# A change to a kernel

A Trainium2 kernel in Tile for eight cores. Each change is traced through the code before it is run; then its result is given, and at the end why.

## The inputs

From the reference program:

~~~python
D_MODEL = 2048
BATCH = 1
SEQ = 256
DEPTH = 1
H_A = 8
KV_A = 2
HPG_A = H_A // KV_A
HD_A = 128
L_CMP = 32
STRIDE_CMP = 16
L_SEL = 64
N_SEL = 8
WIN_A = 512
H_B = 8
KV_B = 2
HPG_B = H_B // KV_B
HD_B = 64
WIN_B = 128
H_C = 4
HD_C = 128
BLK_C = 256
TOPK_C = 3
Q_BLOCK = 128
GATHER_CHUNK = 64
N_GROUPS = 4
EXP_PER_GROUP = 8
N_EXPERTS = N_GROUPS * EXP_PER_GROUP
D_EXPERT = 256
TOPK_EXPERT = 2
LN_EPS = 1e-5
NEG_INF = -1e30
Q_A_W = H_A * HD_A
KV_A_W = 3 * 2 * KV_A * HD_A
GATE_A_W = 3 * H_A
Q_B_W = H_B * HD_B
KV_B_W = KV_B * HD_B
C_W = H_C * HD_C
MERGE_W = 3 * D_MODEL
IN_WIDTHS = (Q_A_W, KV_A_W, GATE_A_W, Q_B_W, KV_B_W, KV_B_W, C_W, C_W, C_W, MERGE_W)
D_IN = sum(IN_WIDTHS)
kernel_name = 'hybrid_nsa_swa_moba_hmoe'
~~~

The reference program's inputs, by name, type and shape, before any split over the cores:

~~~text
x: bfloat16 [1, 256, 2048]
w_in: bfloat16 [1, 2048, 11032]
nsa_cmp_pos: bfloat16 [1, 2, 32, 128]
nsa_cmp_w: bfloat16 [1, 2, 32, 128, 128]
sink_b: bfloat16 [1, 8]
w_br_a: bfloat16 [1, 1024, 2048]
w_br_b: bfloat16 [1, 512, 2048]
w_br_c: bfloat16 [1, 512, 2048]
w_out: bfloat16 [1, 2048, 2048]
ln1_g: bfloat16 [1, 2048]
ln1_b: bfloat16 [1, 2048]
w_group: bfloat16 [1, 2048, 4]
b_group: bfloat16 [1, 4]
w_router: bfloat16 [1, 2048, 32]
b_router: bfloat16 [1, 32]
w_gate: bfloat16 [1, 32, 2048, 256]
w_up: bfloat16 [1, 32, 2048, 256]
w_down: bfloat16 [1, 32, 256, 2048]
ln2_g: bfloat16 [1, 2048]
ln2_b: bfloat16 [1, 2048]
~~~

## The kernel

This version passes the check below. Parts that the changes do not touch are left out, as marked.

~~~python
import contextlib
import numpy as np
import ml_dtypes
from concourse import mybir
import concourse.bass as bass
BF = mybir.dt.bfloat16
F32 = mybir.dt.float32
ACT = mybir.ActivationFunctionType
ALU = mybir.AluOpType
AX = mybir.AxisListType
ds = bass.ds
CORES = ("core_a", "core_b", "hbm")
G8 = [list(range(8))]
ALPHA = 2.0 ** 0.25
EPS = 1e-5
NEG = -1e30
CAP = 64
WBUFS = 12
INF = 4
ENGS = [mybir.EngineType.PE, mybir.EngineType.Activation, mybir.EngineType.DVE, mybir.EngineType.Pool, mybir.EngineType.SP]
def input_shard_spec():
    return {
        "w_br_a": (None, None, CORES),
        "w_br_b": (None, None, CORES),
        "w_br_c": (None, None, CORES),
        "w_out": (None, CORES, None),
        "w_gate": (None, CORES, None, None),
        "w_up": (None, CORES, None, None),
        "w_down": (None, CORES, None, None),
    }
def _rows_table():
    return np.repeat(np.eye(4), 32, 1).astype(np.float32).astype(ml_dtypes.bfloat16)
def _index_table():
    out = np.zeros((8, 16), np.int32)
    out[:, 0] = [1536, 1792, 2048, 2304, 1024, 1280, 768, 3096]
    out[:, 1] = [2584, 2968, 0, 384, 3352, 3736, 4120, 4504]
    out[:, 2] = [2 + 16, 2 + 16, 2 + 16, 3 + 16, 3 + 16, 3 + 16, 12, 13]
    for pid in range(8):
        for r in range(8):
            m3 = 3 if pid in (2, 3) else 0
            out[pid, 3 + r] = ((pid + r // 2) & (3 - m3)) + (m3 & (r % 3))
    return out
# ... lines 43 to 57 left out
def kernel(tc, ins, outs):
    nc = tc.nc
    SYNC = mybir.DependencyInfo(mybir.DependencyClass.Sync, mybir.DependencyReason.DATA)
# ... lines 61 to 63 left out
    with contextlib.ExitStack() as es:
        wp = es.enter_context(tc.sbuf_pool(name="wp", bufs=WBUFS))
        one = es.enter_context(tc.sbuf_pool(name="one", bufs=1))
        psp = es.enter_context(tc.psum_pool(name="psp", bufs=8))
        def bank(name, shape, dt=F32):
            return psp.tile(shape, dt, name=name, tag="bank")
        def wtile(name, shape):
            return wp.tile(shape, BF, name=name, tag="w")
# ... lines 72 to 74 left out
        def wload(out, in_, inflight=3):
            if tiny:
                tload(*tiny.pop(0))
            d = nc.sync.dma_start(out=out, in_=in_)
            if len(stream) >= inflight:
                tc.add_manual_dep(d.ins, stream[-inflight].ins.name, SYNC, reason="pace")
            if hold:
                tc.add_manual_dep(d.ins, hold.pop(), SYNC, reason="exchange first")
            stream.append(d)
            return d
        def sload(out, in_):
            nc.scalar.dma_start(out=out, in_=in_)
        def tload(out, in_):
            nc.sync.dma_start(out=out, in_=in_)
        xn = one.tile([128, 2, 2048], BF, name="xn", tag="N")
        xv = ins["x"][0].rearrange("(c p) d -> p c d", p=128)
        cmr = one.tile([128, 128], F32, name="cmr", tag="mu")
        nc.gpsimd.iota(cmr[:], pattern=[[1, 128]], base=0, channel_multiplier=-1, allow_small_or_imprecise_dtypes=True)
        cb = one.tile([128, 256], BF, name="cb")
        idb, tri = cb[:, 0:128], cb[:, 128:256]
        cmr32 = one.tile([128, 4, 32], F32, name="cmr32")
        nc.gpsimd.iota(cmr32[:], pattern=[[0, 4], [1, 32]], base=0, channel_multiplier=-1, allow_small_or_imprecise_dtypes=True)
        cf = one.tile([128, 256], F32, name="cf")
        idf, blk = cf[:, 0:128], cf[:, 128:256]
        def constants():
            nc.vector.tensor_scalar(idf, cmr[:], 0.0, None, op0=ALU.is_equal)
            c32 = cmr32[:].rearrange("p a b -> p (a b)")
            nc.vector.tensor_scalar(tri, c32, 0.0, None, op0=ALU.is_gt)
            for q in range(4):
                qs = slice(32 * q, 32 * q + 32)
                nc.vector.tensor_scalar(blk[qs], c32[qs], -32.0 * q, 1.0 / 2048, op0=ALU.is_equal, op1=ALU.mult)
# ... lines 106 to 108 left out
        ones = one.tile([128, 128], BF, name="ones")
        nc.gpsimd.memset(ones[:], 0.0)
        nc.gpsimd.memset(ones[0:32], 1.0)
        iot = one.tile([128, CAP, 4], BF, name="iot")
        nc.gpsimd.iota(iot[:], pattern=[[1, CAP], [0, 4]], base=0, channel_multiplier=0, allow_small_or_imprecise_dtypes=True)
        key = one.tile([128, 256], F32, name="key", tag="s3")
        nc.gpsimd.iota(key[:], pattern=[[1, 256]], base=0, channel_multiplier=0, allow_small_or_imprecise_dtypes=True)
        kce = one.tile([128, 15], F32, name="kce")
        nc.gpsimd.iota(kce[:], pattern=[[16, 15]], base=31, channel_multiplier=0, allow_small_or_imprecise_dtypes=True)
        sc = one.tile([128, 12], F32, name="sc")
        class Regs:
            def __init__(self, eng):
                self.pid = eng.partition_id()
                self.made = {}
            def __getattr__(self, k):
                if k not in self.made:
                    sa, pid = nc.s_assert_within, self.pid
                    self.made[k] = {
                        "grp": lambda: sa(pid >> 2, 0, 1),
                        "hlf": lambda: sa(pid >> 1, 0, 3),
                        "par": lambda: sa(pid & 1, 0, 1),
                        "six": lambda: sa((self.hlf + 1) >> 2, 0, 1),
                        "two": lambda: sa((self.hlf + 3) >> 2, 0, 1),
                        "mid": lambda: sa((self.hlf & 1) - self.six, 0, 1),
                        "four": lambda: sa(pid & 3, 0, 3),
                        "third": lambda: sa((pid * 11) >> 5, 0, 2),
                    }[k]()
                return self.made[k]
        rok = sc[:, 5:6]
        def table(eng, pid_, col, lo, hi):
            return eng.value_load(tab_d[ds(pid_, 1), col:col + 1], min_val=lo, max_val=hi)
        rs = Regs(nc.sync)
        pid = rs.pid
        col_a = table(nc.sync, pid, 0, 0, 3096)
        col_b = table(nc.sync, pid, 1, 0, 4504)
        wv = ins["w_in"][0].rearrange("(k p) c -> p k c", p=128)
        wia = wtile("wia", [128, 16, 256])
        for q in range(4):
            wload(wia[:, 4 * q:4 * q + 4], wv[:, 4 * q:4 * q + 4, ds(col_a, 256)], 5)
        lnr = one.tile([4, 4, 512], BF, name="lnr", tag="s7")
        for i, nm in enumerate(("ln1_g", "ln1_b", "ln2_g", "ln2_b")):
            tiny.append((lnr[:, i], ins[nm][0].rearrange("(q f) -> q f", q=4)))
        sel4 = one.tile([4, 128], BF, name="sel4")
        tiny.append((sel4[:], sel4_d[:, :]))
        snk = one.tile([128, 8], BF, name="snk")
        tiny.append((snk[:], ins["sink_b"][0:1, :].partition_broadcast(128)))
        wib = []
        for q in range(2):
            t = wtile(f"wib{q}", [128, 8, 384])
            for hf in range(2):
                kk = 8 * q + 4 * hf
                wload(t[:, 4 * hf:4 * hf + 4], wv[:, kk:kk + 4, ds(col_b, 384)], INF)
            wib.append(t)
        cw = one.tile([128, 2, 4, 128], BF, name="cw", tag="s4")
        for kv in range(2):
            wload(cw[:, kv], ins["nsa_cmp_w"][0, kv].rearrange("l d e -> d l e")[:, ds(pid * 4, 4), :], INF)
        cp8 = one.tile([8, 128], BF, name="cp8")
        for kv in range(2):
            tiny.append((cp8[kv * 4:kv * 4 + 4, :], ins["nsa_cmp_pos"][0, kv][ds(pid * 4, 4), :]))
        wga = one.tile([128, 16, 24], BF, name="wga")
        wload(wga[:], wv[:, :, 2560:2584], INF)
        def wquarter(t, v, n=16):
            for q in range(0, n, 4):
                wload(t[:, q:q + 4], v[:, q:q + 4], INF)
        wmg = []
        def load_mg(i):
            t = wtile(f"wmg{i}", [128, 16, 256])
            for q in range(0, 16, 4):
                wload(t[:, q:q + 4], wv[:, q:q + 4, ds(4888 + i * 2048 + pid * 256, 256)], INF)
            wmg.append(t)
        load_mg(0)
        rb = one.tile([128, 36], BF, name="rb")
        tiny.append((rb[:, 0:4], ins["b_group"][0:1, :].partition_broadcast(128)))
        tiny.append((rb[:, 4:36], ins["b_router"][0:1, :].partition_broadcast(128)))
        load_mg(1)
        load_mg(2)
        wbab = wtile("wbab", [128, 16, 256])
        wba, wbb = wbab[:, 0:8], wbab[0:64, 8:16]
        wquarter(wba, ins["w_br_a"][0].rearrange("(k p) c -> p k c", p=128), 8)
        wload(wbb, ins["w_br_b"][0].rearrange("(k p) c -> p k c", p=64), INF)
        wbc = one.tile([128, 4, 256], BF, name="wbc")
        wload(wbc[:], ins["w_br_c"][0].rearrange("(k p) c -> p k c", p=128), INF)
        wo = wtile("wo", [128, 2, 2048])
        wov = ins["w_out"][0].rearrange("(k p) c -> p k c", p=128)
        for hf in range(4):
            wload(wo[:, hf // 2, hf % 2 * 1024:hf % 2 * 1024 + 1024], wov[:, hf // 2, hf % 2 * 1024:hf % 2 * 1024 + 1024], INF)
        wrf = one.tile([128, 8, 2, 32], BF, name="wrf")
        wload(wrf[:], ins["w_router"][0].rearrange("(c p j) e -> p c j e", p=128, j=2), INF)
        wgf = one.tile([128, 8, 2, 4], BF, name="wgf")
        wload(wgf[:], ins["w_group"][0].rearrange("(c p j) e -> p c j e", p=128, j=2), INF)
        wg, wu, wd = [None] * 4, [None] * 4, [None] * 4
        def after(op, n=INF):
            hold.extend([op.ins.name] * n)
        def load_gu(e):
            for nm, lst in (("w_gate", wg), ("w_up", wu)):
                lst[e] = wtile(f"{nm}{e}", [128, 16, 256])
                for q in range(4):
                    pieces.append((lst[e], ins[nm][0, e].rearrange("(k p) c -> p k c", p=128), 4 * q))
        def load_pieces(n):
            for t, v, q in pieces[:n]:
                wload(t[:, q:q + 4], v[:, q:q + 4], INF)
            del pieces[:n]
        pieces = []
        def load_down():
            for e in range(4):
                wd[e] = wtile(f"wdn{e}", [128, 2, 4, 2, 256])
            for h in range(2):
                for e in range(4):
                    v = ins["w_down"][0, e].rearrange("(k p) (q h c) -> p k q h c", p=128, q=4, h=2)
                    for f in range(2):
                        wload(wd[e][:, f, :, h], v[:, f, :, h], INF)
        load_gu(0)
        load_gu(1)
        load_pieces(12)
        es.enter_context(tc.manual_schedule(engines={mybir.EngineType.PE, mybir.EngineType.Activation,
                                                     mybir.EngineType.DVE, mybir.EngineType.Pool}))
        wrm = one.tile([128, 512], BF, name="wrm", tag="th0")
        nc.vector.memset(wrm[:], 0.0)
        def warm(n, after=None):
            pw_ = bank("pwarm", [128, 512])
            for _ in range(n):
                nc.tensor.matmul(pw_[:], lhsT=wrm[:, 0:128], rhs=wrm[:], start=True, stop=True)
        nc.vector.tensor_scalar(idb, cmr[:], 0.0, None, op0=ALU.is_equal)
        rv, ra, rp = Regs(nc.vector), Regs(nc.scalar), Regs(nc.gpsimd)
        nc.scalar.dma_start(out=sc[:], in_=sc_d[ds(ra.pid, 1), :, :].rearrange("a p f -> p (a f)"))
        zbsel = [None] * 8
        zeng = [nc.vector, nc.scalar, nc.gpsimd] * 3
        early = (0, 2, 3, 5)
        def block_of(r):
            zbsel[r] = table(zeng[r], (rv, ra, rp)[r % 3].pid, 3 + r, 0, 3)
        for r in early:
            block_of(r)
        warm(7)
        rt = Regs(nc.tensor)
        i_qa = table(nc.tensor, rt.pid, 2, 12, 19)
        xT = one.tile([128, 16, 256], BF, name="xT", tag="X")
        for c in range(2):
            for hb in range(2):
                pt = bank("pxt", [128, 8, 128], BF)
                for j in range(8):
                    k = hb * 8 + j
                    nc.tensor.transpose(pt[:, j, :], xn[:, c, k * 128:(k + 1) * 128], idb)
                dst = xT[:, hb * 8:hb * 8 + 8, c * 128:(c + 1) * 128]
                if hb == 0:
                    nc.vector.tensor_copy(dst, pt[:])
                else:
                    nc.scalar.copy(dst, pt[:])
        for k_ in ("grp", "par", "six", "two"):
            getattr(rt, k_)
        bias = one.tile([128, 926], BF, name="bias", tag="s6")
        b_n0, b_n1 = bias[:, 0:128], bias[:, 128:384]
        b_c = [bias[:, 384:399], bias[:, 399:414]]
        b_b1, b_cc = bias[:, 414:670], bias[:, 670:926]
        dist = one.tile([128, 256], F32, name="dist", tag="sg0")
        far = one.tile([128, 256], F32, name="far", tag="sg1")
        def alibi(out, keys, n, t, slope):
            d = dist[:, 0:n]
            nc.vector.tensor_scalar(d, keys, sc[:, t:t + 1], sc[:, slope:slope + 1], op0=ALU.subtract, op1=ALU.mult)
            nc.vector.scalar_tensor_tensor(out, d, NEG, d, op0=ALU.mult, op1=ALU.min)
        def biases():
            alibi(b_n0, key[:, 0:128], 128, 8, 6)
            alibi(b_n1, key[:], 256, 9, 6)
            alibi(b_cc, key[:], 256, 10, 7)
            nc.vector.tensor_scalar(far[:], key[:], sc[:, 8:9], NEG, op0=ALU.is_le, op1=ALU.mult)
            nc.vector.tensor_tensor(b_b1, b_n1, far[:], op=ALU.add)
        biases()
        zs = one.tile([128, 6, 256], BF, name="zs", tag="s5")
        nc.gpsimd.memset(zs[:, 5:6], 0.0)
        zb = one.tile([128, 8, 256], BF, name="zb", tag="zb")
        selx = one.tile([128, 4, 128], BF, name="selx", tag="th1")
        nc.gpsimd.memset(selx[:], 0.0)
        for q in range(4):
            nc.gpsimd.tensor_copy(selx[:, q, 32 * q:32 * q + 32], idb[:, ds(rp.four * 32, 32)])
        om = one.tile([128, 512], BF, name="om")
        onef = one.tile([128, 128], F32, name="onef")
        nc.gpsimd.memset(onef[:], 1.0)
        mhalf = one.tile([128, 1], F32, name="mhalf")
        nc.gpsimd.memset(mhalf[:], -0.5)
        zr = one.tile([128, 24, 256], BF, name="zr", tag="Z")
        zra, zrb = zr[:, 0:16].rearrange("p (r a) t -> p r a t", a=2), zr[:, 16:24]
        cva = one.tile([128, 8, 62], F32, name="cva", tag="s8")
        tg = one.tile([128, 3, 2, 256], BF, name="tg")
        gate_work = [(i, m, q) for i in range(3) for q in range(2) for m in range(2)]
        pgs = {}
        def merge_gates(n):
            for _ in range(n):
                i, m, q = gate_work.pop(0)
                if q == 0:
                    pgs[i, m] = bank("pg", [128, 256])
                for k in range(8 * q, 8 * q + 8):
                    nc.tensor.matmul(pgs[i, m][:], lhsT=wmg[i][:, k, m * 128:(m + 1) * 128], rhs=xT[:, k, :],
                                     start=(k == 0), stop=(k == 15))
                if q == 1:
                    nc.scalar.activation(tg[:, i, m], pgs[i, m][:], ACT.Tanh, scale=0.5)
        def zdyn(b, t0=0, n=256):
            tt = slice(t0, t0 + n) if isinstance(t0, int) else ds(t0, n)
            return zr[:, ds(b, 1), tt].rearrange("p a t -> p (a t)")
        nmx = one.tile([128, 9], F32, name="nmx")
        sm = one.tile([128, 9], F32, name="sm")
        rr = one.tile([128, 9], F32, name="rr")
        widths = [15, 128, 128, 15, 256, 256, 128, 256, 256]
        pb = [one.tile([128, w], BF, name=f"pb{u}") for u, w in enumerate(widths)]
        def pu(u):
            return pb[u][:]
        def logits(ps, b, q, k):
            nc.tensor.matmul(ps, lhsT=idb, rhs=b, start=True, stop=False)
            nc.tensor.matmul(ps, lhsT=q, rhs=k, start=False, stop=True)
        def softmax(u, src):
            nc.scalar.activation(pu(u), src, ACT.Exp, bias=nmx[:, u:u + 1], accum_out=sm[:, u:u + 1])
        def finish(us, gate=None, step=1):
            sl = slice(us[0], us[-1] + 1, step)
            nc.vector.reciprocal(rr[:, sl], sm[:, sl])
            if gate is not None:
                nc.vector.tensor_tensor(rr[:, sl], rr[:, sl], gate, op=ALU.mult)
            for u in us:
                eng = nc.gpsimd if u == 7 else nc.vector
                eng.tensor_scalar(pu(u), pu(u), rr[:, u:u + 1], None, op0=ALU.mult)
        def negmax(sl, src):
            nc.vector.tensor_reduce(nmx[:, sl], src, axis=AX.X, op=ALU.max, negate=True)
        pT = one.tile([128, 11, 128], BF, name="pT", tag="s2")
        tu = [(4, 0), (4, 1), (5, 0), (5, 1), (1, 0), (2, 0), (8, 0), (8, 1), (6, 0), (7, 0), (7, 1)]
        idx = {ub: n for n, ub in enumerate(tu)}
        def transposes(lo, hi, eng):
            pt = bank("ptr", [128, hi - lo, 128], BF)
            for n in range(lo, hi):
                u, kk = tu[n]
                nc.tensor.transpose(pt[:, n - lo, :], pu(u)[:, kk * 128:(kk + 1) * 128], idb)
            eng(pT[:, lo:hi], pt[:])
        with tc.collective(replica_groups=G8, shared_outs=[zr[:], cva[:]], sems=3) as cc:
# ... lines 338 to 360 left out
            lnq = one.tile([128, 4, 512], BF, name="lnq", tag="s8b")
# ... lines 362 to 366 left out
            def own_x(q):
                nc.tensor.matmul(pxo[:], lhsT=selx[:, q], rhs=own[:, q * 512:q * 512 + 512], start=(q == 0), stop=(q == 3))
            own_x(0)
            own_x(1)
            warm(2)
            pcp = bank("pcp", [128, 8], BF)
            nc.tensor.transpose(pcp[:], cp8[:], idb[0:8, 0:8])
            cpT = one.tile([128, 8], BF, name="cpT")
# ... lines 375 to 385 left out
            cvs = one.tile([128, 62], F32, name="cvs")
            nc.vector.tensor_copy(cvs[:], pcv[:].rearrange("p a b -> p (a b)"))
            inc3 = cc.remote_dma_broadcast_einops(cva[:], cvs[:], remote_sem=cc.sems[2], repeat="R p f -> S p R f")
            vn = one.tile([128, 4, 2, 128], BF, name="vn", tag="s3")
# ... lines 390 to 402 left out
            kbt = one.tile([64, 256], BF, name="kbt")
            nc.scalar.copy(kbt[:], pqb[:])
            xres = one.tile([128, 2, 256], F32, name="xres", tag="s1")
# ... lines 406 to 413 left out
            ga = one.tile([128, 2, 24], F32, name="ga")
            nc.scalar.activation(ga[:], pga[:], ACT.Tanh, scale=0.5)
            gs = one.tile([128, 2, 3], F32, name="gs")
            nc.vector.tensor_scalar(gs[:], ga[:, :, ds(rv.pid * 3, 3)], 0.5, 0.5, op0=ALU.mult, op1=ALU.add)
            nc.vector.tensor_tensor(gs[:, 0, 0:1], gs[:, 0, 0:1], rok, op=ALU.mult)
            skf = one.tile([128, 2], F32, name="skf")
# ... lines 420 to 427 left out
            gbf = one.tile([128, 2, 4, 4], F32, name="gbf")
# ... lines 429 to 447 left out
            qb = one.tile([64, 256], BF, name="qb")
# ... lines 449 to 456 left out
        cvr = one.tile([128, 2, 31], F32, name="cvr")
        nc.vector.tensor_reduce(cvr[:].rearrange("p a b -> p (a b)"), cva[:].rearrange("p r f -> p f r"), axis=AX.X, op=ALU.add)
        kvcT = one.tile([128, 2, 15], BF, name="kvcT")
# ... lines 460 to 470 left out
        vcn = one.tile([15, 128], BF, name="vcn")
# ... lines 472 to 482 left out
        pcT = one.tile([15, 2, 128], BF, name="pcT")
# ... lines 484 to 489 left out
        esk = one.tile([128, 2], F32, name="esk")
# ... lines 491 to 510 left out
        oall = one.tile([128, 8, 512], BF, name="oall", tag="R1")
        with tc.collective(replica_groups=G8, shared_outs=[oall[:]], sems=2) as cc:
# ... lines 513 to 525 left out
            gw = one.tile([128, 16, 36], F32, name="gw")
            cpr = one.tile([128, 2, 36], F32, name="cpr")
            bw = one.tile([128, 16, 36], F32, name="bw", tag="s2")
            cc.wait_inc(cc.sems[1], inc2, acquire=[oall[:, :, 0:256]])
            cc.wait_inc(cc.sems[0], inc, acquire=[oall[:, :, 256:512]])
        mg = one.tile([128, 2, 256], BF, name="mg")
        mus = [one.tile([128, 3, 256], F32, name=f"mu{m}", tag=("mu", "zb")[m]) for m in range(2)]
        osh = one.tile([64, 8, 256], BF, name="osh", tag="s7")
# ... lines 534 to 559 left out
            def mms(s2_, a, m):
                for q in range(4):
                    nc.tensor.matmul(pps_[s2_][32 * q:32 * q + 32, a], lhsT=lhs(m, 2 * s2_ + a), rhs=rhs(m, q, h),
                                     start=(m == 0), stop=(m == 1))
# ... lines 564 to 580 left out
        def send_half(cc, ysrc, ydst, h):
            return cc.remote_dma_broadcast_einops(ydst[:, h], ysrc[:, h], remote_sem=cc.sems[h], rearrange="R p S f -> S p R f")
        sq = one.tile([128, 256], F32, name="sq")
        def sum_half(nm, ydst, h):
            pys = bank(nm + "s", [128, 256])
            for r in range(8):
                nc.tensor.matmul(pys[:], lhsT=idb, rhs=ydst[:, h, r], start=(r == 0), stop=(r == 7))
            return pys
        def moment_half(pst, st, h):
            nc.tensor.matmul(pst[:], lhsT=blk, rhs=st[:, h], start=(h == 0), stop=(h == 1))
        def moments(nm, pst):
            nmean = one.tile([128, 1], F32, name=nm + "nmean")
            nc.vector.tensor_scalar(nmean[:], pst[:, 0:1], -1.0, None, op0=ALU.mult)
            var = one.tile([128, 1], F32, name=nm + "var")
            nc.vector.scalar_tensor_tensor(var[:], nmean[:], pst[:, 0:1], pst[:, 1:2], op0=ALU.mult, op1=ALU.add)
            nc.vector.tensor_scalar(var[:], var[:], 0.0, EPS, op0=ALU.max, op1=ALU.add)
            rstd = one.tile([128, 1], F32, name=nm + "rstd")
            nc.gpsimd.tensor_tensor(rstd[:], var[:], mhalf[:], op=ALU.pow)
            return nmean[:], rstd
        y1 = one.tile([128, 2, 8, 256], BF, name="y1", tag="N")
        ya1 = one.tile([128, 2, 8, 256], BF, name="ya1", tag="R2")
        with tc.collective(replica_groups=G8, shared_outs=[ya1[:]], sems=2) as cc:
# ... lines 603 to 606 left out
                incs.append(send_half(cc, y1, ya1, h))
            after(last)
            load_gu(2)
            load_gu(3)
            load_pieces(8)
            for i, t in ((0, gw), (1, bw)):
                nc.vector.tensor_reduce(cpr[:, i], t[:].rearrange("p c e -> p e c"), axis=AX.X, op=ALU.add)
            warm(6)
            pcs = bank("pcs", [128, 72])
            nc.tensor.matmul(pcs[:], lhsT=onef[:], rhs=cpr[:].rearrange("p a b -> p (a b)"), start=True, stop=True)
            csum = one.tile([128, 36], F32, name="csum")
            nc.vector.tensor_copy(csum[:], pcs[:, 0:36])
            crow = one.tile([128, 36], F32, name="crow")
            nc.vector.tensor_tensor(crow[:], pcs[:, 36:72], rb[:], op=ALU.add)
            for h in range(2):
                cc.wait_inc(cc.sems[h], incs[h], acquire=[ya1[:, h]])
        z1 = one.tile([128, 2, 256], F32, name="z1", tag="s3")
        zg = one.tile([128, 2, 256], F32, name="zg", tag="s5")
        zT = one.tile([128, 2, 2, 128], F32, name="zT", tag="s2")
        st1 = one.tile([128, 2, 2], F32, name="st1")
        plg = bank("plg", [128, 36])
        def z_half(h, pys):
            nc.vector.scalar_tensor_tensor(z1[:, h], pys[:], 0.5, xres[:, h], op0=ALU.mult, op1=ALU.add,
                                           accum_out=st1[:, h, 0:1])
            nc.scalar.activation(sq[:], z1[:, h], ACT.Square, accum_out=st1[:, h, 1:2])
            nc.gpsimd.tensor_tensor(zg[:, h], z1[:, h], lnq[:, 0, h * 256:(h + 1) * 256], op=ALU.mult)
        def zt_half(h):
            pzt = bank("pzt", [128, 2, 128])
            zv = z1[:, h].rearrange("p (f j) -> p j f", j=2)
            for j in range(2):
                nc.tensor.transpose(pzt[:, j, :], zv[:, j], idf)
            nc.vector.tensor_copy(zT[:, h], pzt[:])
        def logit_half(h):
            for j in range(2):
                for q in range(4):
                    nc.tensor.matmul(plg[32 * q:32 * q + 32, :], lhsT=zT[:, h, j, 32 * q:32 * q + 32], rhs=gw[:, 4 * q + 2 * h + j, :],
                                     start=(h == 0 and j == 0), stop=(h == 1 and j == 1))
        z_half(0, sum_half("l1", ya1, 0))
        warm(2)
        zt_half(0)
        def bc(ap, n):
            return ap.unsqueeze(len(ap.shape)).to_broadcast(list(ap.shape) + [n])
        def small(nm, w, dt=F32):
            return one.tile([128, w], dt, name=nm)
        x1b = one.tile([128, 2, 256], BF, name="x1b", tag="x1b")
        t1 = one.tile([128, 2, 256], F32, name="t1", tag="s4")
        xall = one.tile([128, 2, 8, 256], BF, name="xall", tag="R1")
        cwr = one.tile([128, 8, 32], BF, name="cwr")
        x1f = one.tile([128, 2, 256], F32, name="x1f", tag="s1")
        with tc.collective(replica_groups=G8, shared_outs=[xall[:], cwr[:]], sems=3) as cc:
            pys = sum_half("l1", ya1, 1)
            logit_half(0)
            pst1 = bank("l1p", [128, 2])
            moment_half(pst1, st1, 0)
            z_half(1, pys)
            zt_half(1)
            moment_half(pst1, st1, 1)
            nmean, rstd = moments("l1", pst1)
            logit_half(1)
            slg = one.tile([128, 36], F32, name="slg")
            nc.scalar.mul(slg[:], plg[:], 2048.0)
            plt = bank("plt", [128, 36])
            nc.tensor.matmul(plt[:], lhsT=blk, rhs=slg[:], start=True, stop=True)
            incs = []
            def centre(h, gain, zg_, t_, nm_, eng=nc.vector):
                eng.scalar_tensor_tensor(t_[:, h], gain[:, h * 256:h * 256 + 256], nm_, zg_[:, h], op0=ALU.mult, op1=ALU.add)
            def shift(eng, h, t_, bias_, rstd_, out_):
                return eng.scalar_tensor_tensor(out_[:, h], t_[:, h], rstd_[:], bias_[:, h * 256:h * 256 + 256], op0=ALU.mult, op1=ALU.add)
            def send_x(h):
                incs.append(cc.remote_dma_broadcast_einops(xall[:, h], x1b[:, h], remote_sem=cc.sems[h], repeat="R p f -> S p R f"))
            centre(0, lnq[:, 0], zg, t1, nmean)
            centre(1, lnq[:, 0], zg, t1, nmean)
            shift(nc.vector, 0, t1, lnq[:, 1], rstd, x1b)
            send_x(0)
            xm = one.tile([128, 256], F32, name="xm", tag="sg0")
            nc.scalar.mul(xm[:], t1[:, 1], rstd[:])
            nc.gpsimd.tensor_tensor(x1b[:, 1], xm[:], lnq[:, 1, 256:512], op=ALU.add)
            send_x(1)
            tl, lg = small("tl", 36), small("lg", 36)
            nc.vector.scalar_tensor_tensor(tl[:], csum[:], nmean, plt[:], op0=ALU.mult, op1=ALU.add)
            nc.vector.scalar_tensor_tensor(lg[:], tl[:], rstd[:], crow[:], op0=ALU.mult, op1=ALU.add)
            ngm = small("ngm", 1)
            nc.vector.tensor_reduce(ngm[:], lg[:, 0:4], axis=AX.X, op=ALU.max, negate=True)
            eg, sge = small("eg", 4), small("sge", 1)
            nc.scalar.activation(eg[:], lg[:, 0:4], ACT.Exp, bias=ngm[:], accum_out=sge[:])
            pen, el = small("pen", 4), small("el", 32)
            nc.vector.tensor_scalar(pen[:], lg[:, 0:4], ngm[:], 0.0, op0=ALU.add, op1=ALU.is_lt)
            nc.vector.scalar_tensor_tensor(el[:].rearrange("p (g e) -> p g e", g=4), bc(pen[:], 8), NEG,
                                           lg[:, 4:36].rearrange("p (g e) -> p g e", g=4), op0=ALU.mult, op1=ALU.add)
            m8 = small("m8", 8)
            nc.vector.max(m8[:], el[:])
            dl, td, rg, w1, w2 = [small(n_, 1) for n_ in ("dl", "td", "rg", "w1", "w2")]
            nc.vector.tensor_tensor(dl[:], m8[:, 1:2], m8[:, 0:1], op=ALU.subtract)
            nc.scalar.activation(td[:], dl[:], ACT.Tanh, scale=0.5)
            nc.vector.reciprocal(rg[:], sge[:])
            nc.vector.tensor_scalar(rg[:], rg[:], 0.25, None, op0=ALU.mult)
            c1, c2 = small("c1", 32), small("c2", 32)
            nc.vector.tensor_scalar(c2[:], el[:], m8[:, 1:2], None, op0=ALU.is_equal)
            nc.vector.tensor_scalar(c1[:], el[:], m8[:, 0:1], None, op0=ALU.is_equal)
            nc.vector.tensor_scalar(w2[:], td[:], rg[:], rg[:], op0=ALU.mult, op1=ALU.add)
            nc.vector.scalar_tensor_tensor(w1[:], rg[:], 2.0, w2[:], op0=ALU.mult, op1=ALU.subtract)
            nc.vector.tensor_scalar(c2[:], c2[:], w2[:], None, op0=ALU.mult)
            cwm = small("cwm", 32, BF)
            last = nc.vector.scalar_tensor_tensor(cwm[:], c1[:], w1[:], c2[:], op0=ALU.mult, op1=ALU.max)
            inc3 = cc.remote_dma_broadcast_einops(cwr[:], cwm[:], remote_sem=cc.sems[2], repeat="R p f -> S p R f")
            after(last)
            load_pieces(12)
            load_down()
            for h in range(2):
                nc.vector.scalar_tensor_tensor(x1f[:, h], t1[:, h], rstd[:], lnq[:, 1, h * 256:h * 256 + 256], op0=ALU.mult, op1=ALU.add)
            for h in range(2):
                cc.wait_inc(cc.sems[h], incs[h], acquire=[xall[:, h]])
            cc.wait_inc(cc.sems[2], inc3, acquire=[cwr[:]])
        warm(15)
        sel = one.tile([128, 8, 4], BF, name="sel")
        nc.vector.tensor_scalar(sel[:], cwr[:, :, ds(rv.pid * 4, 4)], 0.0, None, op0=ALU.is_gt)
        pps = bank("pps", [128, 8, 4])
        nc.tensor.matmul(pps[:], lhsT=tri, rhs=sel[:], start=True, stop=False)
        for s_ in range(7):
            nc.tensor.matmul(pps[:, s_ + 1:], lhsT=ones, rhs=sel[:, s_:s_ + 1].to_broadcast([128, 7 - s_, 4]), start=False, stop=(s_ == 6))
        pos = one.tile([128, 8, 4], F32, name="pos")
        nc.vector.tensor_scalar(pos[:], sel[:], -4096.0, 4096.0, op0=ALU.mult, op1=ALU.add)
        posb = one.tile([128, 8, 4], BF, name="posb")
        nc.vector.tensor_tensor(posb[:], pos[:], pps[:], op=ALU.add)
        cw4 = one.tile([128, 8, 4], BF, name="cw4")
        nc.vector.tensor_copy(cw4[:], cwr[:, :, ds(rv.pid * 4, 4)])
        iot4 = iot[:]
        def slots(posb_):
            gt = one.tile([128, 8, CAP, 4], BF, name="gt", tag="s7")
            for hf in range(2):
                ss = slice(4 * hf, 4 * hf + 4)
                nc.vector.tensor_tensor(gt[:, ss], iot4.unsqueeze(1).to_broadcast([128, 4, CAP, 4]),
                                        posb_[:, ss].unsqueeze(2).to_broadcast([128, 4, CAP, 4]), op=ALU.is_equal)
            gwt = one.tile([32, 8, 4, CAP], BF, name="gwt", tag="zb")
            nc.gpsimd.tensor_tensor(gwt[:].rearrange("p s e c -> p s c e"), gt[0:32],
                                    cw4[0:32].unsqueeze(2).to_broadcast([32, 8, CAP, 4]), op=ALU.mult)
            return gt, gwt
        def gather(gt):
            xg = one.tile([128, 16, 4 * CAP], BF, name="xg", tag="X")
            for h in range(2):
                pxg = [bank(f"pxg{q}", [128, 2, 4 * CAP]) for q in range(4)]
                for j in range(2):
                    for s_ in range(8):
                        for q in range(4):
                            nc.tensor.matmul(pxg[q][:, j], lhsT=xall[32 * q:32 * q + 32, h, s_, j * 128:(j + 1) * 128],
                                             rhs=gt[32 * q:32 * q + 32, s_].rearrange("p c e -> p (c e)"), start=(s_ == 0), stop=(s_ == 7))
                for q in range(4):
                    dst = xg[:, 4 * q + 2 * h:4 * q + 2 * h + 2].rearrange("p k (e c) -> p k e c", e=4)
                    src = pxg[q][:].rearrange("p k (c e) -> p k e c", e=4)
                    if q % 2:
                        nc.scalar.copy(dst, src)
                    else:
                        nc.vector.tensor_copy(dst, src)
            return xg
        gt, gwt = slots(posb)
        pct = bank("pct", [128, 4])
        for s_ in range(8):
            nc.tensor.matmul(pct[:], lhsT=ones, rhs=sel[:, s_], start=(s_ == 0), stop=(s_ == 7))
        most = one.tile([128, 1], F32, name="most")
        nc.vector.tensor_reduce(most[:], pct[:], axis=AX.X, op=ALU.max)
        mosti = one.tile([128, 1], mybir.dt.int32, name="mosti")
        nc.vector.tensor_copy(mosti[:], most[:])
        warm(3)
        xg = gather(gt)
        yg = one.tile([128, 2, 2, 4, 256], BF, name="yg", tag="N")
        aT = one.tile([128, 2, 2, 2 * CAP], BF, name="aT")
        korder = [4 * q + 2 * h + j for h in range(2) for q in range(4) for j in range(2)]
        def gate_up(pr, mid=None):
            pgu = [bank(f"pgu{g}", [128, 256]) for g in range(2)]
            order = [(n, g) for n in range(8) for g in range(2)] + [(n, g) for g in range(2) for n in range(8, 16)]
            for c, (n, g) in enumerate(order):
                if c == 22 and mid:
                    mid()
                for i in range(2):
                    e = 2 * pr + i
                    nc.tensor.matmul(pgu[g][CAP * i:CAP * i + CAP], lhsT=xg[:, korder[n], e * CAP:(e + 1) * CAP],
                                     rhs=(wg, wu)[g][e][:, korder[n]], start=(n == 0), stop=(n == 15))
            th = one.tile([128, 256], F32, name=f"th{pr}", tag=f"th{pr}")
            nc.scalar.activation(th[:], pgu[0][:], ACT.Tanh, scale=0.5)
            sg = one.tile([128, 256], F32, name=f"sg{pr}", tag=f"sg{pr}")
            nc.vector.scalar_tensor_tensor(sg[:], th[:], 1.0, pgu[0][:], op0=ALU.add, op1=ALU.mult)
            a_ = one.tile([128, 256], BF, name=f"a{pr}")
            nc.vector.tensor_tensor(a_[:], sg[:], pgu[1][:], op=ALU.mult)
            return a_
        def act_t(pr, a_):
            pat = bank("pat", [128, 2, 128], BF)
            for f in range(2):
                nc.tensor.transpose(pat[:, f], a_[:, f * 128:f * 128 + 128], idb)
            (nc.scalar.copy if pr else nc.vector.tensor_copy)(aT[:, pr], pat[:])
        def down(pr, h, mid=None):
            dst = yg[:, pr, h]
            for q2 in range(2):
                if q2 and mid:
                    mid()
                pd = bank("pd", [128, 2, 256])
                for a in range(2):
                    for f in range(2):
                        for i in range(2):
                            e = 2 * pr + i
                            nc.tensor.matmul(pd[64 * i:64 * i + 64, a], lhsT=aT[:, pr, f, CAP * i:CAP * i + CAP], rhs=wd[e][:, f, 2 * q2 + a, h],
                                             start=(f == 0), stop=(f == 1))
                if q2 % 2:
                    nc.scalar.copy(dst[:, 2 * q2:2 * q2 + 2], pd[:])
                else:
                    nc.vector.tensor_copy(dst[:, 2 * q2:2 * q2 + 2], pd[:])
        def slots_t(gwt, tag=None):
            pgT = bank("pgT", [128, 2, 8, 32], BF)
            for pr in range(2):
                for s_ in range(8):
                    nc.tensor.transpose(pgT[:, pr, s_, :], gwt[:, s_, 2 * pr:2 * pr + 2, :].rearrange("p e s -> p (e s)"), idb[0:32, 0:32])
            gT = one.tile([128, 2, 8, 32], BF, name="gT", tag=tag or "gT")
            nc.scalar.copy(gT[:], pgT[:])
            return gT
        a0 = gate_up(0)
        a1 = gate_up(1, lambda: act_t(0, a0))
        gT = slots_t(gwt)
        y2 = one.tile([128, 2, 8, 256], BF, name="y2", tag="Z")
        ya2 = one.tile([128, 2, 8, 256], BF, name="ya2", tag="R2")
        def scatter(h):
            partial_half("pyc", y2, h, lambda pr, s_: gT[:, pr, s_, :], lambda pr, q, h: yg[:, pr, h, q], True)
        def overflow(hs):
            with tc.If(nmost > CAP):
                ov = one.tile([128, 4096], BF, name="ov", tag="X")
                yx = ov[0:CAP, 0:2048].rearrange("p (q c) -> p q c", q=4)
                gto = ov[:, 2048:2560].rearrange("p (s c) -> p s c", s=8)
                gwo = ov[0:32, 2560:3072].rearrange("p (s c) -> p s c", s=8)
                gTo = ov[0:CAP, 3072:3104]
                xgo = ov[:, 3328:3584].rearrange("p (q c) -> p q c", q=4)
                ao = ov[0:CAP, 3584:3840]
                aTo = ov[:, 3840:3968].rearrange("p (f c) -> p f c", f=2)
                npx = 4 * (256 // CAP - 1)
                posx = ov[:, 3968:3968 + 8 * npx].rearrange("p (s n) -> p s n", s=8)
                acc = one.tile([CAP, 2, 256], F32, name="acc", tag="s3")
                rgm = one.tile([128, 4], F32, name="rgm", tag="ga")
                nc.vector.tensor_reduce(rgm[:], idb.rearrange("p (q t) -> p q t", q=4), axis=AX.X, op=ALU.add)
                gtm = wtile("ovgt", [128, 8, 4, CAP])
                wgu = wtile("ovgu", [128, 2, 4, 256])
                wdo = wtile("ovd", [128, 2, 512])
                xc = one.tile([128, 8, 128], BF, name="xc", tag="zb")
                tho = one.tile([CAP, 2, 256], F32, name="tho", tag="s5")
                for p in range(256 // CAP - 1):
                    nc.vector.tensor_scalar(posx[:, :, 4 * p:4 * p + 4], posb[:], -float(CAP * (p + 1)), None, op0=ALU.add)
                with tc.For_i(0, nc.s_assert_within(((nmost + (CAP - 1)) >> 6) * 4 - 4, 0, npx)) as n:
                    e = nc.s_assert_within(n & 3, 0, 3)
                    nc.vector.tensor_tensor(gto, iot4[:, :, 0].unsqueeze(1).to_broadcast([128, 8, CAP]),
                                            posx[:, :, ds(n, 1)].to_broadcast([128, 8, CAP]), op=ALU.is_equal)
                    for s_ in range(8):
                        nc.vector.tensor_tensor(gtm[:, s_], gto[:, s_].unsqueeze(1).to_broadcast([128, 4, CAP]),
                                                rgm[:].unsqueeze(2).to_broadcast([128, 4, CAP]), op=ALU.mult)
                    nc.vector.tensor_tensor(gwo, gto[0:32], cw4[0:32, :, ds(e, 1)].to_broadcast([32, 8, CAP]), op=ALU.mult)
                    nc.vector.memset(acc[:], 0.0)
                    with tc.For_i(0, 4) as hj:
                        hh, jj = nc.s_assert_within(hj >> 1, 0, 1), nc.s_assert_within(hj & 1, 0, 1)
                        nc.vector.tensor_copy(xc[:], xall[:, ds(hh, 1), :, ds(jj * 128, 128)].rearrange("p a s f -> p (a s) f"))
                        px = bank("px", [128, 4, CAP])
                        for s_ in range(8):
                            nc.tensor.matmul(px[:], lhsT=xc[:, s_], rhs=gtm[:, s_], start=(s_ == 0), stop=(s_ == 7))
                        nc.vector.tensor_copy(xgo, px[:])
                        for g, nm in enumerate(("w_gate", "w_up")):
                            src = ins[nm][0, ds(e, 1)].rearrange("a (q r) c -> r (a q) c", q=4)
                            nc.sync.dma_start(out=wgu[:, g], in_=src[ds(hj * 128, 128)])
                        pgu = bank("pgu", [CAP, 2, 256])
                        for q in range(4):
                            nc.tensor.matmul(pgu[:], lhsT=xgo[:, q], rhs=wgu[:, :, q], start=(q == 0), stop=(q == 3))
                        nc.vector.tensor_tensor(acc[:], acc[:], pgu[:], op=ALU.add)
                    nc.scalar.activation(tho[:, 0], acc[:, 0], ACT.Tanh, scale=0.5)
                    nc.vector.scalar_tensor_tensor(tho[:, 1], tho[:, 0], 1.0, acc[:, 0], op0=ALU.add, op1=ALU.mult)
                    nc.vector.tensor_tensor(ao, tho[:, 1], acc[:, 1], op=ALU.mult)
                    pao = bank("pao", [128, 2, CAP], BF)
                    for f in range(2):
                        nc.tensor.transpose(pao[:, f], ao[:, 128 * f:128 * f + 128], idb[0:CAP, 0:CAP])
                    nc.scalar.copy(aTo, pao[:])
                    pdo = bank("pdo", [CAP, 512])
                    for q in range(4):
                        src = ins["w_down"][0, ds(e, 1)].rearrange("a (f r) c -> r (a f) c", f=2)
                        nc.sync.dma_start(out=wdo[:], in_=src[:, :, q * 512:q * 512 + 512])
                        for f in range(2):
                            nc.tensor.matmul(pdo[:], lhsT=aTo[:, f], rhs=wdo[:, f], start=(f == 0), stop=(f == 1))
                        nc.scalar.copy(yx[:, q], pdo[:])
                    with tc.For_i(0, 8) as s_:
                        pgo = bank("pgo", [CAP, 32], BF)
                        nc.tensor.transpose(pgo[:], gwo[:, ds(s_, 1)].rearrange("p a c -> p (a c)"), idb[0:32, 0:32])
                        nc.scalar.copy(gTo, pgo[:])
                        pso = bank("pso", [128, 2, 256])
                        for q in range(4):
                            nc.tensor.matmul(pso[32 * q:32 * q + 32], lhsT=gTo, rhs=yx[:, q], start=True, stop=True)
                        dst = y2[:, hs, ds(s_, 1)].rearrange("p h a f -> p h (a f)")
                        nc.vector.tensor_tensor(dst, dst, pso[:, hs], op=ALU.add)
        with tc.collective(replica_groups=G8, shared_outs=[ya2[:]], sems=2) as cc:
            down(0, 0, lambda: act_t(1, a1))
            down(1, 0)
            scatter(0)
            nmost = nc.values_load(mosti[0:1, 0:1], engines=ENGS, min_val=0, max_val=256)
            overflow(slice(0, 1))
            inc = send_half(cc, y2, ya2, 0)
            down(0, 1)
            down(1, 1)
            scatter(1)
            cc.wait_inc(cc.sems[0], inc, acquire=[ya2[:, 0]])
            pys0 = sum_half("l2", ya2, 0)
            overflow(slice(1, 2))
            inc2 = send_half(cc, y2, ya2, 1)
            cc.wait_inc(cc.sems[1], inc2, acquire=[ya2[:, 1]])
        z2 = one.tile([128, 2, 256], F32, name="z2", tag="s3")
        z2g = one.tile([128, 2, 256], F32, name="z2g", tag="s5")
        st2 = one.tile([128, 2, 2], F32, name="st2")
        for h in range(2):
            pys = pys0 if h == 0 else sum_half("l2", ya2, 1)
            nc.vector.scalar_tensor_tensor(z2[:, h], x1f[:, h], ALPHA, pys[:], op0=ALU.mult, op1=ALU.add, accum_out=st2[:, h, 0:1])
            nc.scalar.activation(sq[:], z2[:, h], ACT.Square, accum_out=st2[:, h, 1:2])
            nc.gpsimd.tensor_tensor(z2g[:, h], z2[:, h], lnq[:, 2, h * 256:(h + 1) * 256], op=ALU.mult)
            if h == 0:
                pst2 = bank("l2p", [128, 2])
            moment_half(pst2, st2, h)
        nmean2, rstd2 = moments("l2", pst2)
        ob = one.tile([128, 2, 256], BF, name="ob", tag="x1b")
        t2 = one.tile([128, 2, 256], F32, name="t2", tag="s4")
        oa = one.tile([128, 2, 8, 256], BF, name="oa", tag="R1")
        with tc.collective(replica_groups=G8, shared_outs=[oa[:]], sems=2) as cc:
            incs = []
            for h in range(2):
                centre(h, lnq[:, 2], z2g, t2, nmean2)
            for h in range(2):
                nc.vector.scalar_tensor_tensor(ob[:, h], t2[:, h], rstd2[:], lnq[:, 3, h * 256:h * 256 + 256], op0=ALU.mult, op1=ALU.add)
                incs.append(cc.remote_dma_broadcast_einops(oa[:, h], ob[:, h], remote_sem=cc.sems[h], repeat="R p f -> S p R f"))
            for h in range(2):
                cc.wait_inc(cc.sems[h], incs[h], acquire=[oa[:, h]])
        for h in range(2):
            for q in range(4):
                eng = nc.sync if q % 2 == 0 else nc.scalar
                c0 = q * 512 + h * 256
                eng.dma_start(out=outs[0][0][:, c0:c0 + 256].rearrange("(s t) f -> t s f", s=8), in_=oa[32 * q:32 * q + 32, h])
~~~

## The check

Each version is built for the chip and then run in the instruction-level simulator with its race detector on. The run must end, and the outputs must be finite and agree with the reference within bounds. A version can fail by a data race, a semaphore race, a deadlock, NaN or inf, wrong values, a read of memory that it has not written, or a refusal by the build. The simulator fills memory that was never written with NaN and refuses most reads of bytes that still belong to an earlier tile. Tile gives a tile its slot at its first write; tiles of one tag take their slots in the order in which the code first writes them, while other ready work may be reordered; a deadlock over slots is found when the kernel is built.

## Change 1, to the kernel above

~~~diff
--- before.py
+++ after.py
@@ -219,7 +219,7 @@
                         wload(wd[e][:, f, :, h], v[:, f, :, h], INF)
         load_gu(0)
         load_gu(1)
-        load_pieces(12)
+        load_pieces(13)
         es.enter_context(tc.manual_schedule(engines={mybir.EngineType.PE, mybir.EngineType.Activation,
                                                      mybir.EngineType.DVE, mybir.EngineType.Pool}))
         wrm = one.tile([128, 512], BF, name="wrm", tag="th0")
@@ -710,7 +710,7 @@
             last = nc.vector.scalar_tensor_tensor(cwm[:], c1[:], w1[:], c2[:], op0=ALU.mult, op1=ALU.max)
             inc3 = cc.remote_dma_broadcast_einops(cwr[:], cwm[:], remote_sem=cc.sems[2], repeat="R p f -> S p R f")
             after(last)
-            load_pieces(12)
+            load_pieces(11)
             load_down()
             for h in range(2):
                 nc.vector.scalar_tensor_tensor(x1f[:, h], t1[:, h], rstd[:], lnq[:, 1, h * 256:h * 256 + 256], op0=ALU.mult, op1=ALU.add)
@@ -904,6 +904,7 @@
             scatter(1)
             cc.wait_inc(cc.sems[0], inc, acquire=[ya2[:, 0]])
             pys0 = sum_half("l2", ya2, 0)
+            warm(4)
             overflow(slice(1, 2))
             inc2 = send_half(cc, y2, ya2, 1)
             cc.wait_inc(cc.sems[1], inc2, acquire=[ya2[:, 1]])
~~~

### Trace

1. The diff, hunk by hunk.
 - Hunk 1: `load_pieces(12)` becomes `load_pieces(13)` before the manual schedule. It touches the `pieces` list, the `stream` pacing and the weight tiles of tag "w".
 - Hunk 2: the later `load_pieces(12)` after `after(last)` becomes `load_pieces(11)`. It touches the same list and the `hold` list.
 - Hunk 3: `warm(4)` is added between `sum_half("l2", ya2, 0)` and `overflow(slice(1, 2))`. It touches one PSUM tile of tag "bank" and reads `wrm`, which has tag "th0".

2. Piece counts. `load_gu(e)` appends 2 tensors x 4 quarters = 8 pieces. `load_gu(0)` and `load_gu(1)` give 16. Before: 12 taken, 4 left; +16 = 20; `load_pieces(8)` leaves 12; `load_pieces(12)` leaves 0. After: 13 taken, 3 left; +16 = 19; 8 taken, 11 left; 11 taken, 0 left. Every piece is still loaded once.

3. Which tile does piece 13 write? Order: w_gate0 is 0–3, w_up0 4–7, w_gate1 8–11, w_up1 12–15. The thirteenth piece is index 12, the first write of w_up1, so that tile takes its slot earlier. WBUFS is 12. First writes in code order: wia 1, wib0 2, wib1 3, wmg0–2 4–6, wbab 7, wo 8, w_gate0 9, w_up0 10, w_gate1 11, w_up1 12. Left-out lines 72–74 are short and lines 338 on follow later, so the printed tiles number exactly 12. The twelfth needs no release, so the earlier write waits for no slot.

4. Do tag-w orders change? w_up1 was the next first write anyway: `load_pieces(8)` formerly began with w_up1's four quarters and then took w_gate2's four. Now it takes three quarters of w_up1, four of w_gate2, and then the first quarter of w_up2. So w_up2's first write moves into the `after(last)` block at the y1 collective. Order by tile stays w_up1, w_gate2, w_up2, w_gate3, w_up3, wdn0–3.

5. Which slots do the moved tiles need? w_gate2 is the thirteenth and takes a slot of a dead tile such as wia; w_up2 is the fourteenth and takes one such as wib0. Projection weights are read before these sends, in the first collective. Their readers do not depend on later weights, so the w_up2 load can start without a cycle.

6. Does `hold` line up? `after(last)` extends four names, and each of the next four `wload` calls pops one. With 8 pieces all four are consumed; with 11 pieces likewise. The twelve pops are identical names per group, so the moved piece changes nothing but which loads carry the edge. Piece 13 in hunk 1 sees an empty `hold`, and pacing `stream[-4]` refers to an earlier load. Tiny transfers pop one per `wload`; the tiny queue drains before there, since many loads follow its last append.

7. Added `warm(4)`: `pw_ = bank("pwarm", [128, 512])` is 2 KiB per partition, one whole bank. It reads `wrm[:, 0:128]` and `wrm[:]`. Who owns the bytes of `wrm` now? `wrm` has tag "th0" in pool `one` with bufs=1. Its 512 bf16 are 1024 bytes. In `gate_up(0)`, `th = one.tile([128, 256], F32, name=f"th{pr}", tag=f"th{pr}")` with pr=0 takes tag "th0", also 1024 bytes.

8. Order of the uses. Earlier warm calls: `warm(7)`, `warm(2)`, `warm(6)`, `warm(2)`, `warm(15)`, `warm(3)`. The last, `warm(3)`, stands before `xg = gather(gt)` and therefore before `a0 = gate_up(0)`. The new call stands after `scatter(1)`, long after th0 is written by `nc.scalar.activation(th[:], pgu[0][:], ACT.Tanh, scale=0.5)`.

9. What happens then? The tile th0 needs the single slot held by `wrm`. The release of `wrm` depends on all its accessors, and the new matmuls are accessors issued later on TensorE. th0's write waits for that release; the new matmuls follow, in PE program order under the manual schedule, the transposes of a0 in `act_t(0, a0)`, whose input depends on `sg`, which reads `th`. So the activation waits for the warm matmuls and they wait for the activation's result: a cycle over a slot.

10. Could it instead become a read of stale bytes? That would need the slot given to th0 while `wrm` still has a reader. The release is placed after all accessors, so the builder meets an unsatisfiable slot request rather than a run reaching the read. The same clash lies in no other tag: "th1" is `selx`, last read by `own_x`.

11. PSUM: the new bank is one of 8 rotating, and pys0 remains live across it. With pys0 and pw_ live, later px, pgu and pdo banks still fit, so no second fault appears there.

12. Weighing: the load moves close by count and slot. The new `warm(4)` revives `wrm` after its slot has been asked for by th0, on every schedule. The forecast is a deadlock over the slot of tag "th0", found at build; a refused stale read is the less likely form.

Verdict before the run: it deadlocks (chance of passing: 3 in 100).

### Result

The version deadlocked.

~~~text
concourse.bass_interp.DeadlockException: Deadlock detected!
Tile th0_1574 (needed by I-1575, InstActivation from kernel.py::785) is waiting for a slot of tag 'th0' (without tag= or offset=, a tile's tag is its name) of pool 'one' (bufs=1); all of that tag's slots are held by wrm_224.
If the tiles on a line above must be live at the same time, raise bufs= for their tag or give some of them another tag.
Core 0, ins I-1577, InstTensorScalarPtr from kernel.py::787 deadlocked waiting for instruction I-1575, InstActivation from kernel.py::785 to complete in instruction I-1577
Core 0, ins I-1579, InstTensorTensor from kernel.py::789 deadlocked waiting for instruction I-1577, InstTensorScalarPtr from kernel.py::787 to complete in instruction I-1579
Core 0, ins I-1627, InstMatmult from kernel.py::794 deadlocked waiting for instruction I-1579, InstTensorTensor from kernel.py::789 to complete in instruction I-1627
Core 0, ins I-1628, InstMatmult from kernel.py::794 deadlocked waiting for instruction I-1579, InstTensorTensor from kernel.py::789 to complete in instruction I-1628
Core 0, ins I-1628, InstMatmult from kernel.py::794 deadlocked waiting for instruction I-1627, InstMatmult from kernel.py::794 to start in instruction I-1628
Core 0, ins I-1629, InstTensorCopy from kernel.py::795 deadlocked waiting for instruction I-1627, InstMatmult from kernel.py::794 to complete in instruction I-1629
Core 0, ins I-1629, InstTensorCopy from kernel.py::795 deadlocked waiting for instruction I-1628, InstMatmult from kernel.py::794 to complete in instruction I-1629
Core 0, ins I-1629, InstTensorCopy from kernel.py::795 deadlocked waiting for instruction I-1579, InstTensorTensor from kernel.py::789 to start in instruction I-1629
Core 0, ins I-1630, InstMatmult from kernel.py::782 deadlocked waiting for instruction I-1628, InstMatmult from kernel.py::794 to start in instruction I-1630
Core 0, ins I-1631, InstMatmult from kernel.py::782 deadlocked
~~~

## Trying a fix

Step 9 found it: th0_1574, wanted by the ACTIVATE I-1575, waits for wrm_224, held by the late `warm(4)`; I-1577 and I-1579 follow. The late call needs written operands from a tile live anyway: `lnq[:, 0]` fits, costs no space and spares `wrm`.

~~~diff
--- before.py
+++ after.py
@@ -225,8 +225,9 @@
         wrm = one.tile([128, 512], BF, name="wrm", tag="th0")
         nc.vector.memset(wrm[:], 0.0)
-        def warm(n, after=None):
+        def warm(n, after=None, src=None):
             pw_ = bank("pwarm", [128, 512])
+            src = wrm[:] if src is None else src
             for _ in range(n):
-                nc.tensor.matmul(pw_[:], lhsT=wrm[:, 0:128], rhs=wrm[:], start=True, stop=True)
+                nc.tensor.matmul(pw_[:], lhsT=src[:, 0:128], rhs=src, start=True, stop=True)
         nc.vector.tensor_scalar(idb, cmr[:], 0.0, None, op0=ALU.is_equal)
         rv, ra, rp = Regs(nc.vector), Regs(nc.scalar), Regs(nc.gpsimd)
@@ -905,5 +906,5 @@
             cc.wait_inc(cc.sems[0], inc, acquire=[ya2[:, 0]])
             pys0 = sum_half("l2", ya2, 0)
-            warm(4)
+            warm(4, src=lnq[:, 0])
             overflow(slice(1, 2))
             inc2 = send_half(cc, y2, ya2, 1)
~~~

The last reader of `wrm` is again `warm(3)`, before `gate_up(0)`, so th0 gets its slot. `lnq` is read here as [128, 512] bfloat16, was read by both `centre` calls and stays live for `lnq[:, 2]` and `lnq[:, 3]`, so no slot moves. One PSUM bank beside `pys0` fits in eight. What remains is a hidden fault in the moved loads, whose 13 + 8 + 11 pieces add up and whose reused slots come from dead projection weights. Chance of passing: 91 in 100.

The patched version passed the check.

The run confirms that the deadlock is gone with the moved loads and the four late matmuls in place; it did not test the loads alone, and the patched version was not run on a chip. The patch cures the fault: no late call reads `wrm`. It gives up only the zero operands. Giving `th` for pr = 0 its own tag would also remove the clash, at 1024 more bytes per partition. That "slots come from dead projection weights" is a guess at left-out lines.

## Why change 1 failed

The rule that decides the case is Tile's: a tile's slot is free only after all of its accessors, and with bufs=1 a tag has one slot. The build's message bears it out by naming the holder. `tc.manual_schedule` fixes TensorE's order, so the late readers cannot move ahead of the work that waits for the slot. Before the change, `warm(3)` was the last printed use of `wrm`, ahead of `gather(gt)` and `gate_up(0)`, and that order protected the shared tag.

On a chip. The build stops while the instructions are being ordered, so no program exists and nothing reaches a chip.

The trace in hindsight. Steps 7 to 9 decided it, and by the real cause.

Step 6 is false in "The twelve pops are identical names per group". `after` extends `hold` by n = INF = 4 and `wload` pops one name per call, so each group is 4 pops, and the two printed calls make 8.

The piece counts of step 2 (13, 3, 19, 11, 0) and the twelve printed tag-w tiles of step 3 recount correctly. Step 5's claim about the readers of `wia` and `wib0`, and step 10's that `selx` is "last read by `own_x`", rest on left-out lines. The patched version keeps `load_pieces(13)` and passes, which settles in the simulator the doubt over the moved loads as part of the whole change.

To carry over. When a call to a helper such as `warm` is added late, find every tile the helper reads or writes that was made before the call, and check whether a later tile that needs its slot is first written before the new call: with bufs=1 that is the next tile of the tag, with more bufs it may be the next or one further on. If so, check whether the new reader stands behind work that depends on that later tile.
